# A change to a kernel

A Trainium2 kernel in raw Bass. Each change is traced through the code before it is run; then its result is given, and at the end why.

## The inputs

From the reference program:

~~~python
D_MODEL = 2048
BATCH = 1
SEQ = 512
DEPTH = 1
D_MIX = D_MODEL
W_POOL = D_MIX // 4
W_CONV = D_MIX // 4
W_DSA = D_MIX // 4
W_NSA = D_MIX - W_POOL - W_CONV - W_DSA
HEAD_DIM = 128
POOL_WINDOWS = (2, 4, 8, 16)
N_POOL_GROUPS = len(POOL_WINDOWS)
POOL_GROUP = W_POOL // N_POOL_GROUPS
CONV_WIDTH = 31
DSA_HEADS = W_DSA // HEAD_DIM
IDX_HEADS = 8
IDX_DIM = 64
DSA_TOPK_MAX = 256
NSA_HEADS = W_NSA // HEAD_DIM
NSA_CMP_BLOCK = 32
NSA_CMP_STRIDE = 16
NSA_SEL_BLOCK = 64
NSA_SEL_TOPK = 16
NSA_WINDOW = 512
Q_BLOCK = 128
D_FF = ((8 * D_MODEL + 3 * 256 - 1) // (3 * 256)) * 256
DN_ALPHA = (2 * DEPTH) ** 0.25
DN_BETA = (8 * DEPTH) ** -0.25
ATTN_SCALE = HEAD_DIM ** -0.5
IDX_SCALE = (IDX_HEADS * IDX_DIM) ** -0.5
IN_SIZES = (
    W_POOL,
    W_CONV, W_CONV,
    W_DSA, HEAD_DIM, HEAD_DIM,
    IDX_HEADS * IDX_DIM, IDX_DIM, IDX_HEADS,
    W_NSA,
    HEAD_DIM, HEAD_DIM,
    HEAD_DIM, HEAD_DIM,
    HEAD_DIM, HEAD_DIM,
    NSA_HEADS * 3,
)
def setup_inputs(seed: int = 0) -> dict:
    key = jax.random.key(seed)
    ks = jax.random.split(key, 24)
    L = DEPTH
    def nrm(k, shape, scale):
        return jax.random.normal(k, shape, jnp.float32) * scale
    return {
        'x': nrm(ks[0], (BATCH, SEQ, D_MODEL), 1.0),
        'w_in': nrm(ks[1], (L, D_MODEL, D_IN), D_MODEL ** -0.5),
        'w_out': nrm(ks[2], (L, D_MIX, D_MODEL), D_MIX ** -0.5 * DN_BETA),
        'pool_w': nrm(ks[3], (L, N_POOL_GROUPS, POOL_GROUP, POOL_GROUP), POOL_GROUP ** -0.5),
        'pool_scale': 1.0 + nrm(ks[4], (L, W_POOL), 0.1),
        'conv_w': nrm(ks[5], (L, CONV_WIDTH, W_CONV), CONV_WIDTH ** -0.5),
        'conv_b': nrm(ks[6], (L, W_CONV), 0.02),
        'conv_ln_g': 1.0 + nrm(ks[7], (L, W_CONV), 0.05),
        'conv_ln_b': nrm(ks[8], (L, W_CONV), 0.02),
        'conv_pw_w': nrm(ks[9], (L, W_CONV, W_CONV), W_CONV ** -0.5),
        'conv_pw_b': nrm(ks[10], (L, W_CONV), 0.02),
        'cmp_pos_k': nrm(ks[11], (L, NSA_CMP_BLOCK, HEAD_DIM), 0.1),
        'cmp_pos_v': nrm(ks[12], (L, NSA_CMP_BLOCK, HEAD_DIM), 0.1),
        'cmp_k_w1': nrm(ks[13], (L, NSA_CMP_BLOCK * HEAD_DIM, HEAD_DIM), (NSA_CMP_BLOCK * HEAD_DIM) ** -0.5),
        'cmp_k_w2': nrm(ks[14], (L, HEAD_DIM, HEAD_DIM), HEAD_DIM ** -0.5),
        'cmp_v_w1': nrm(ks[15], (L, NSA_CMP_BLOCK * HEAD_DIM, HEAD_DIM), (NSA_CMP_BLOCK * HEAD_DIM) ** -0.5),
        'cmp_v_w2': nrm(ks[16], (L, HEAD_DIM, HEAD_DIM), HEAD_DIM ** -0.5),
        'ln1_g': 1.0 + nrm(ks[17], (L, D_MODEL), 0.05),
        'ln1_b': nrm(ks[18], (L, D_MODEL), 0.02),
        'ln2_g': 1.0 + nrm(ks[19], (L, D_MODEL), 0.05),
        'ln2_b': nrm(ks[20], (L, D_MODEL), 0.02),
        'w_gate_up': nrm(ks[21], (L, D_MODEL, 2 * D_FF), D_MODEL ** -0.5),
        'w_down': nrm(ks[22], (L, D_FF, D_MODEL), D_FF ** -0.5 * DN_BETA),
    }
def setup_inputs(seed=0):
    import zlib
    import numpy as np
    out = dict(_drawn_inputs(seed))
    spreads = {}
    factors = {'conv_b': 8.0,
     'conv_ln_g': 6.256,
     'conv_ln_b': 24.303,
     'conv_pw_b': 8.0,
     'cmp_pos_k': 8.0,
     'cmp_pos_v': 7.445,
     'cmp_k_w1': 4.116,
     'cmp_k_w2': 4.119,
     'ln1_b': 2.731,
     'ln2_b': 2.875,
     'pool_scale': 3.813}
    for name, (base, spread) in spreads.items():
        noise = np.random.default_rng([zlib.crc32(name.encode()), seed]).standard_normal(out[name].shape)
        drawn = base * np.exp(spread * noise) if base else spread * noise
        out[name] = jnp.asarray(drawn.astype(out[name].dtype))
    for name, factor in factors.items():
        out[name] = (out[name] * factor).astype(out[name].dtype)
    return out
~~~

## The kernel

This version passes the check below. Parts that the changes do not touch are left out, as marked.

~~~python
from collections import namedtuple
from contextlib import ExitStack
import numpy as np
import concourse.bass as bass
from concourse import mybir
F32 = mybir.dt.float32
F32R = mybir.dt.float32r
ALU = mybir.AluOpType
ACT = mybir.ActivationFunctionType
AX = mybir.AxisListType
P = 128
SEQ = 512
D_MODEL = 2048
KT = D_MODEL // P
TT = SEQ // P
# ... lines 16 to 30 left out
SLAB = 2048
# ... lines 32 to 59 left out
X1_BANKS = [0, 1, 2, 3, 4, 5, 0, 1, 2, 3, 6, 7, 0, 1, 2, 3]
# ... lines 61 to 63 left out
GRAN = SLAB // 2
SHIFT = 8
HALF_TOKS = SEQ // 2
# ... lines 67 to 69 left out
S_ORDER = ("s1", "s2", "s4", "s3")
# ... lines 71 to 80 left out
def build(nc, x, x_t, w_in, w_out, pool_w, pool_scale, conv_w, conv_b, conv_ln_g, conv_ln_b, conv_pw_w,
          conv_pw_b, cmp_pos_k, cmp_pos_v, cmp_k_w1, cmp_k_w2, cmp_v_w1, cmp_v_w2, ln1_g, ln1_b,
          ln2_g, ln2_b, w_gate_up, w_down, out):
    with ExitStack() as ctx:
        def sb(name, shape, dt=F32, where=ctx):
            return where.enter_context(nc.sbuf_tensor(name, shape, dt))
        def sem(name):
            return ctx.enter_context(nc.semaphore(name))
        psum = ctx.enter_context(nc.psum_tensor("psum", [P, 8, SEQ], F32))
        eps = sb("eps", [P, 1])
        std = sb("std", [P, TT])
        w_room = sb("w_room", [P, 4 * SLAB + P + SHIFT], F32R)
        w_hi, w_lo = (w_room[:, SHIFT + at:SHIFT + at + 2 * SLAB].rearrange("p (s n) -> p s n", s=2)
                      for at in (0, 2 * SLAB + P))
        act = sb("act", [P, 2, KT, SEQ], F32R)
        act_hi, act_lo = act[:, 0, :, :], act[:, 1, :, :]
        raw = sb("raw", [P, 2, SLAB])
        stats = sb("stats", [P, TT, 4, 6])
        moments = sb("moments", [P, TT, 2])
        rstd = sb("rstd", [P, TT])
        shift = sb("shift", [P, TT])
        ident = sb("ident", [P, P])
        mixing = ExitStack()
        with mixing:
            def sbm(name, shape):
                return sb(name, shape, F32, mixing)
# ... lines 107 to 122 left out
            row_max = sbm("row_max", [P, RING])
            neg_max = sbm("neg_max", [P, RING])
            row_sum = sbm("row_sum", [P, RING])
            row_inv = sbm("row_inv", [P, RING])
            cmp_m = sbm("cmp_m", [P, 16])
            cmp_r = sbm("cmp_r", [P, 16])
        feed = ExitStack()
        feed_ctx = ctx.enter_context(feed)
# ... lines 131 to 145 stand in the diff
        first_norm = ExitStack()
# ... lines 147 to 152 stand in the diff
        ln2_gain = sb("ln2_gain", [P, D_MODEL], F32, feed)
        ln2_bias = sb("ln2_bias", [P, D_MODEL], F32, feed)
        gains, biases = (ln1_gain, ln2_gain), (ln1_bias, ln2_bias)
        x_raw = proj[:, 0:KT, :]
        vec_nat = sel[0:VEC_ROWS, 0:SEQ]
        pos_nat = sel[0:2 * CMP_BLOCK, SEQ:SEQ + P]
        later = cmp_p[:, 0:P]
        ones = cmp_p[:, P:2 * P]
# ... lines 161 to 167 left out
        spare_1, spare_2 = ((x_room[:, at:at + SLAB], x_room[:, at + SLAB:at + 2 * SLAB])
                            for at in (SHIFT, SHIFT + 2 * SLAB))
        late = [(x_room[:, at:at + GRAN], x_room[:, at + GRAN:at + 2 * GRAN]) for at in range(0, 8 * GRAN, 2 * GRAN)]
        raw_slot = [raw[:, i // 2, (i % 2) * GRAN:(i % 2 + 1) * GRAN] for i in range(4)] + \
            [raw_c[:, i, :] for i in range(2)]
        def ring_hi(at):
            r = at % 4
            return w_room[:, r * GRAN:r * GRAN + GRAN]
        def ring_lo(at):
            r = at % 4
            return w_room[:, P + (4 + r) * GRAN:P + (4 + r) * GRAN + GRAN]
        def h_part(j, part):
            return (h01, h23)[j // 2][:, part, j % 2, :]
        kh = KT // 2
        s_hi = {"s1": xs_1[:, :, 0, :], "s2": xs_2[:, :, 0, :], "s4": xs_4[:, :, 0, :],
# ... lines 183 to 189 stand in the diff
        hid = temps[:, 3:5, :].rearrange("p a n -> p (a n)")
        r1 = [psum[:, 4 + i, 0:HALF_TOKS] for i in range(2)]
        r2, r3 = psum[:, 6, 0:HALF_TOKS], psum[:, 7, 0:HALF_TOKS]
        pt_flat = pt[:, :, :].rearrange("p a b -> p (a b)")
        aux_weights = {"v0": proj[:, S_IQ:S_IQ + 4, :].rearrange("p k s -> p (k s)"), "v1": raw[:, 1, :],
                       "pool": pt_flat[:, 0:SEQ], "pw": pt_flat[:, SEQ:SEQ + SLAB]}
        raw_loaded = [sem(f"raw_loaded{i}") for i in range(2)]
        aux_loaded = {name: sem(f"aux_loaded_{name}") for name in aux_weights}
# ... lines 198 to 261 left out
        resid_loaded = sem("resid_loaded")
        ln_loaded = sem("ln_loaded")
        tile_done = sem("tile_done")
        tile_added = sem("tile_added")
        var_ready = sem("var_ready")
        std_done = sem("std_done")
        rstd_ready = sem("rstd_ready")
# ... lines 269 to 274 stand in the diff
        hid_ready = sem("hid_ready")
# ... lines 276 to 282 stand in the diff
        hi_ready = sem("hi_ready")
        lo_ready = sem("lo_ready")
        t_ready = sem("t_ready")
        gran_done = sem("gran_done")
        down_tile = sem("down_tile")
        tail_tile = sem("tail_tile")
        late_low = sem("late_low")
# ... lines 290 to 322 left out
        def _(sp):
            def load(slot, src, shape_k):
                dst = raw[:, slot, 0:shape_k * (SLAB // shape_k)].rearrange("p (k n) -> p k n", k=shape_k)
# ... lines 326 to 328 left out
            def half_slab(n, h):
                dst = raw[:, n, h * GRAN:(h + 1) * GRAN].rearrange("p (k n) -> p k n", n=P)
# ... lines 331 to 343 left out
            for n in (2, 3):
                sp.wait_ge(half_lo, n + 1)
                load(n % 2, win[:, :, C_IQ + n * P:C_IQ + (n + 1) * P], KT)
            sp.wait_ge(split_done, N_IKWG - 1)
            ikwg = raw[:, 0, 0:KT * (W_IKW + W_NG)].rearrange("p (k n) -> p k n", k=KT)
            nc.sync.dma_start(ikwg[:, :, 0:W_IKW], win[:, :, C_IK:C_IK + W_IKW]).then_inc(raw_loaded[0], 16)
            nc.sync.dma_start(ikwg[:, :, W_IKW:], win[:, :, C_NG:C_NG + W_NG]).then_inc(raw_loaded[0], 16)
            with sp.Fori(0, 4) as c:
                sp.wait_ge(split_done, 2 * c + (N_CONV - 1))
                load(1, win[:, :, bass.ds(c * P + C_G, P)], KT)
                sp.wait_ge(split_done, 2 * c + N_CONV)
                load(0, win[:, :, bass.ds(c * P + C_A, P)], KT)
            def pairs(count, first, column):
                with sp.Fori(0, count) as c:
                    sp.wait_ge(split_done, 2 * c + (first - 1))
                    load(1, win[:, :, bass.ds(c * (2 * P) + column, P)], KT)
                    sp.wait_ge(split_done, 2 * c + first)
                    load(0, win[:, :, bass.ds(c * (2 * P) + (column + P), P)], KT)
# ... lines 362 to 385 left out
            nc.sync.dma_start(acc[:, :, :], x_dram).then_inc(resid_loaded, 16)
            nc.sync.dma_start(ln1_gain[:, :], ln1_g.to_broadcast([P, D_MODEL])).then_inc(ln_loaded, 16)
            nc.sync.dma_start(ln1_bias[:, :], ln1_b.to_broadcast([P, D_MODEL])).then_inc(ln_loaded, 16)
# ... lines 389 to 392 left out
            def gate_up(first, chunk):
                for u in range(2):
                    sp.wait_ge(split_done, first + (u - 1))
                    load((u + 1) % 2, wgu[:, :, bass.ds(chunk * P + u * D_FF, P)], KT)
# ... lines 397 to 409 left out
            def load_down(slot, group, d):
                dst = raw_slot[slot].rearrange("p (k n) -> p k n", n=SEQ)
                n, half = d // 2, d % 2
                nc.sync.dma_start(dst, wdown[:, bass.ds(group * 4 + 2 * half, 2), n * SEQ:(n + 1) * SEQ])\
# ... lines 414 to 491 left out
            nc.sync.dma_start(ln2_gain[:, :], ln2_g.to_broadcast([P, D_MODEL])).then_inc(ln_loaded, 16)
            nc.sync.dma_start(ln2_bias[:, :], ln2_b.to_broadcast([P, D_MODEL])).then_inc(ln_loaded, 16)
            def store(i, ready, blocks):
                sp.wait_ge(y_ready[i], ready)
                cols = slice(blocks[0] * SEQ, (blocks[-1] + 1) * SEQ)
                nc.sync.dma_start(out_dram[:, i, cols], acc[:, i, cols]).then_inc(stored, 16)
# ... lines 498 to 503 left out
        def _(pool):
            nc.gpsimd.memset(ident[:, :], 0.0).then_inc(const_ready, 1)
            pool.wait_ge(const_ready, 1)
            nc.gpsimd.affine_select(out=ident[:, :], in_=ident[:, :], compare_op=ALU.not_equal, fill=1.0,
                                    base=0, pattern=[[-1, P]], channel_multiplier=1).then_inc(ident_ready, 1)
            def split(slot, loads, n, words=SLAB, dst=None, used=-1):
# ... lines 510 to 519 left out
                nc.gpsimd.tensor_tensor(lo, raw[:, slot, 0:words], hi.bitcast(F32), ALU.subtract)\
# ... lines 521 to 545 left out
            split(0, 48, N_IKWG, KT * (W_IKW + W_NG))
# ... lines 547 to 562 left out
            def split_piece(m, c):
                slot, cols = (m + 1) % 2, slice(c * SLAB // 4, (c + 1) * SLAB // 4)
# ... lines 565 to 571 left out
                nc.gpsimd.tensor_tensor(w_lo[:, slot, cols], raw[:, slot, cols],
                                        w_hi[:, slot, cols].bitcast(F32), ALU.subtract).then_inc(piece_lo, 1)
# ... lines 574 to 598 left out
            for piece in range(4):
                pool.wait_ge(hi_ready, first_tail + 2 * piece + 2)
                nc.gpsimd.tensor_tensor(late[piece][1], raw_slot[TAIL_SLOTS[4 + piece][0]],
                                        late[piece][0].bitcast(F32), ALU.subtract).then_inc(late_low, 1)
        @block.tensor
        def _(pe):
# ... lines 605 to 609 left out
            def feature_slab(bank, slot, ready, m=P):
                pe.wait_ge(split_done, ready)
                for k in range(KT):
                    cols = slice(k * m, (k + 1) * m)
                    mm = passes(psum[0:m, bank, :], w_hi[:, slot, cols], w_lo[:, slot, cols],
                                act_hi[:, k, :], act_lo[:, k, :], k == 0, k == KT - 1)
# ... lines 616 to 627 left out
            def part_slab(n, ks, done):
                for k in ks:
                    cols = slice(k * P, (k + 1) * P)
# ... lines 631 to 634 left out
                    mm = passes(psum[:, n % 2, :], w_hi[:, n % 2, cols], w_lo[:, n % 2, cols],
                                act_hi[:, k, :], act_lo[:, k, :], k == 0, k == KT - 1)
                if ks[-1] == KT - 1:
# ... lines 638 to 641 left out
            for n in range(2):
                part_slab(n, range(kh, KT), 2 + n)
            pe.wait_ge(bank_free[0], 1)
            part_slab(2, range(0, kh), 4)
            part_slab(2, range(kh, KT), 5)
# ... lines 647 to 649 left out
            for c in range(4):
                nc.tensor.transpose(psum[:, 7, c * VEC_ROWS:(c + 1) * VEC_ROWS],
                                    sel[0:VEC_ROWS, c * P:(c + 1) * P], ident[0:VEC_ROWS, 0:VEC_ROWS])
            nc.tensor.transpose(psum[:, 7, 4 * VEC_ROWS:4 * VEC_ROWS + 2 * CMP_BLOCK], pos_nat,
                                ident[0:2 * CMP_BLOCK, 0:2 * CMP_BLOCK]).then_inc(vec_t, 1)
# ... lines 655 to 657 left out
            for i in range(TT):
                mm = nc.tensor.transpose(psum[:, 6, i * width:(i + 1) * width],
                                         proj[0:width, S_IKWG, i * P:(i + 1) * P], ident[0:width, 0:width])
            mm.then_inc(iwg_t, 1)
            pe.wait_ge(ik_dup, 16)
            for e in range(3 * IDX_HEADS):
# ... lines 664 to 666 left out
                half = slice(64 * (h % 2), 64 * (h % 2) + 64)
                keys = proj[0:64, S_IKWG, 0:(i + 1) * P] if h % 2 == 0 else ik_high[:, 0:(i + 1) * P]
                nc.tensor.matmul(psum[:, 2 + e % 4, 0:(i + 1) * P], proj[half, S_IQ + h // 2, i * P:(i + 1) * P],
# ... lines 670 to 676 left out
            for v, slot in enumerate((S_DV, S_SV, S_WV)):
                copied(pe, SLAB_OF[slot])
                for j in range(TT):
                    mm = nc.tensor.transpose(psum[:, 4 + v, j * P:(j + 1) * P], proj[:, slot, j * P:(j + 1) * P],
                                             ident[:, :])
# ... lines 682 to 731 left out
            for kv in range(2):
                pe.wait_ge(cmp_pre_ready, kv + 1)
                mm = nc.tensor.matmul(psum[:, 0, P + kv * CMP_BLOCK:P + kv * CMP_BLOCK + N_CMP],
                                      cmp_pre[:, kv * P:(kv + 1) * P], ident[0:N_CMP, 0:N_CMP],
# ... lines 736 to 759 left out
            def turn(g):
# ... lines 761 to 766 left out
                for j in range(i + 1):
                    mm = nc.tensor.transpose(psum[:, 4 + g % 2, j * P:(j + 1) * P],
                                             proj[:, T_SLOTS[g % RING], j * P:(j + 1) * P], ident[:, :])
# ... lines 770 to 788 left out
            def out_tile(n, part, i, slab, last=None):
                toks, out_ap = slice(i * P, (i + 1) * P), psum[:, 4 * (n % 2) + i, :]
                w_h, w_l = slab
                for k in range(4):
                    t, cols = 4 * part + k, slice(k * SEQ, (k + 1) * SEQ)
# ... lines 794 to 798 left out
            for g in range(TURN_LAG, N_TILES + WEIGH_LAG):
# ... lines 800 to 815 left out
                if g == HEADS * TT:
                    pe.wait_ge(cmp_prob, 1)
                    for h in range(HEADS):
                        if h >= 2:
                            pe.wait_ge(cmp_t_ready, h - 1)
                        for i in range(TT):
                            e = h * TT + i
                            mm = nc.tensor.matmul(psum[0:N_CMP, h % 2, i * P:(i + 1) * P],
                                                  cmp_p[:, e * N_CMP:(e + 1) * N_CMP], ident[:, :],
# ... lines 825 to 843 left out
                mm = out_tile(3, 0, i, ring(FF0 - 4))
            mm.then_inc(slab_done, 1)
            def turn_x1(i):
                pe.wait_ge(x1_ready[i], 1)
                for q in range(4):
                    e = 4 * i + q
                    if e in (10, 11):
# ... lines 851 to 856 stand in the diff
                        mm = nc.tensor.transpose(psum[:, X1_BANKS[e], k * P:(k + 1) * P],
                                                 acc[:, i, (4 * q + k) * P:(4 * q + k + 1) * P], ident[:, :])
                    mm.then_inc(x1_t, 1)
            for i in range(TT):
                if i >= 2:
                    turn_x1(i - 2)
                parts = [(1, spare_2), (2, spare_1), (3, ring(FF0 - 3))]
                if i == TT - 1:
                    parts = parts[2:] + parts[:2]
                for e, (part, slab) in enumerate(parts):
                    if i == 0:
                        pe.wait_ge(split_done, FF0 - 3 + part)
                    mm = out_tile(3, part, i, slab, last=e == 2)
                    if i == TT - 1:
# ... lines 871 to 890 stand in the diff
                    pe.wait_ge(split_done, FF0 + 1 + u)
                    for k in range(KT):
                        cols = slice(k * P, (k + 1) * P)
                        mm = passes(psum[:, 4 + u, toks], w_hi[:, 1 - u, cols], w_lo[:, 1 - u, cols],
# ... lines 895 to 912 stand in the diff
            early, after = slice(0, HALF_TOKS), slice(HALF_TOKS, SEQ)
            def product(ch, e, out_ap, mov_hi, mov_lo, opens):
                pe.wait_ge(lo_ready, ch.q + e + 1)
                stat_hi, stat_lo = ring_hi(ch.at + e), ring_lo(ch.at + e)
                for k in range(kh):
                    cols = slice(k * P, (k + 1) * P)
                    nc.tensor.matmul(out_ap, stat_hi[:, cols], mov_hi[:, k, :], start=opens and k == 0, stop=False,
                                     skip_group_check=not opens)
                    nc.tensor.matmul(out_ap, stat_hi[:, cols], mov_lo[:, k, :], start=False, stop=False,
                                     skip_group_check=not opens)
                    mm = nc.tensor.matmul(out_ap, stat_lo[:, cols], mov_hi[:, k, :], start=False, stop=k == kh - 1,
                                          skip_group_check=not opens)
                mm.then_inc(gran_done, 1)
            def chunk(ch, first=False):
                pe.wait_ge(c11_done, ch.m + 1)
# ... lines 928 to 946 stand in the diff
                pe.wait_ge(p67_copied, ch.m + 1)
                product(ch, 6, r2, act_hi[:, kh:KT, after], act_lo[:, kh:KT, after], False)
            def down_products(i, k, stat, w_h, w_l, col):
                toks, cols, out_ap = slice(i * P, (i + 1) * P), slice(col * SEQ, (col + 1) * SEQ), psum[:, stat, :]
                nc.tensor.matmul(out_ap, h_part(k, 0)[:, toks], w_h[:, cols], start=k == 0, stop=False)
                nc.tensor.matmul(out_ap, h_part(k, 1)[:, toks], w_h[:, cols], start=False, stop=False)
                return nc.tensor.matmul(out_ap, h_part(k, 0)[:, toks], w_l[:, cols], start=False, stop=k == 3)
            def down(g, pieces, ahead=0):
                for d in pieces:
                    n, half = d // 2, d % 2
# ... lines 957 to 959 left out
                    for i in range(TT):
                        if half == 0:
                            pe.wait_ge(tile_added, g * 16 + (4 * n + TILES0 + 12 + i + 1 + 16 * ahead))
                        for k in (2 * half, 2 * half + 1):
# ... lines 964 to 966 left out
                        elif half == 1:
# ... lines 968 to 1009 left out
        def _(act):
            def half_high(n, h):
                at = slice(h * GRAN, (h + 1) * GRAN)
                nc.scalar.copy(w_hi[:, n % 2, at], raw[:, n % 2, at]).then_inc(half_hi, 1)
            for j in range(4):
# ... lines 1015 to 1017 left out
                for k in range(4 * j, 4 * j + 4):
                    nc.scalar.copy(act_hi[:, k, :], x_raw[:, k, :]).then_inc(xt_hi, 1)
# ... lines 1020 to 1072 left out
            for v, slot in enumerate((S_DV, S_SV, S_WV)):
                act.wait_ge(v_t, v + 1)
                nc.scalar.copy(proj[:, slot, :], psum[:, 4 + v, :]).then_inc(v_nat, 1)
            for kv in range(2):
                act.wait_ge(aux_used, 2 * kv + 2)
                nc.scalar.copy(cmp_pre[:, kv * P:(kv + 1) * P], psum[0:N_CMP, kv, 0:P]).then_inc(cmp_pre_ready, 1)
# ... lines 1079 to 1113 left out
            for h in range(HEADS):
                cols = slice(h * TT * N_CMP, (h + 1) * TT * N_CMP)
                nc.scalar.activation(cmp_p[:, cols], cmp_p[:, cols], ACT.Exp, scale=SLOPES_NSA[h])\
                    .then_inc(cmp_exp, 1)
            def turned(g):
# ... lines 1119 to 1123 left out
                nc.scalar.copy(dst, psum[:, 4 + g % 2, 0:(i + 1) * P].rearrange("p (b s) -> p b s", s=P))\
                    .then_inc(pt_ready, 1)
            def head_out(u):
                if closes_head(u):
                    o = head_of(u)
                    act.wait_ge(pv_done, u + 1)
                    nc.scalar.copy(act_hi[:, MIX_ORDER[8 + o], :], psum[:, 6 + o % 2, :]).then_inc(mix_hi, 1)
# ... lines 1131 to 1136 left out
                    head_out((g - OUT_LAG) // TT)
            def deviation(i, half):
                act.wait_ge(var_ready, TT * half + i + 1)
                nc.scalar.activation(std[:, i:i + 1], moments[:, i, 1:2], ACT.Sqrt, bias=eps[:, :])\
                    .then_inc(std_done, 1)
            def x1_high(i):
                for q in range(4):
                    e = 4 * i + q
# ... lines 1145 to 1150 stand in the diff
                x1_high(i - 1)
            x1_high(TT - 1)
            def gate(j):
                act.wait_ge(slab_done, FF0 + 2 + j)
                if j == 1:
# ... lines 1156 to 1166 stand in the diff
                nc.scalar.copy(ring_hi(at), src).then_inc(hi_ready, 1)
            def chunk_high(ch, e):
                if e == 0:
                    act.wait_ge(block_loaded[2 + ch.par], ch.k1)
                elif e in (1, 2):
                    act.wait_ge(t_ready, ch.m * 4 + e)
                elif e == 3:
                    act.wait_ge(block_loaded[4], ch.k2)
# ... lines 1175 to 1184 left out
            def tail_high(d):
# ... lines 1186 to 1189 left out
                else:
                    nc.scalar.copy(late[d - 4][0], raw_slot[slot]).then_inc(hi_ready, 1)
# ... lines 1192 to 1194 left out
            def early_high(h, ready):
                act.wait_ge(h1_ready, ready)
                nc.scalar.copy(h_part(h, 0)[:, 0:HALF_TOKS], p6_temp).then_inc(hid_hi, 1)
            def after_high(h, ready):
                act.wait_ge(h2_ready, ready)
                nc.scalar.copy(h_part(h, 0)[:, HALF_TOKS:SEQ], p67_temp).then_inc(hid_hi, 1)
            def chunk(ch, following, earlier=None, held=False):
                act.wait_ge(gran_done, ch.q + 1)
                nc.scalar.copy(p1_temp[ch.par], r1[ch.par]).then_inc(p1_copied, 1)
# ... lines 1204 to 1207 left out
                nc.scalar.copy(p5_temp, r3).then_inc(p5_copied, 1)
# ... lines 1209 to 1211 left out
                nc.scalar.copy(p6_temp, r2).then_inc(p6_copied, 1)
# ... lines 1213 to 1217 left out
                nc.scalar.copy(p67_temp, r2).then_inc(p67_copied, 1)
# ... lines 1219 to 1227 left out
                nc.scalar.activation(p1_temp[ch.par], p1_temp[ch.par], ACT.Silu).then_inc(g2_ready, 1)
                following(3)
            def down(g, held, following):
                for d in range(8):
                    act.wait_ge(gran_done, g * PER_GROUP + (DOWN_AT + d + 1))
                    if d < 4:
                        down_high(g, d + 4)
                    else:
# ... lines 1236 to 1253 stand in the diff
            residual(2)
            residual(3)
            act.wait_ge(slab_done, FF0 + 4)
            chunk_high(c2, 2)
            chunk_high(c2, 3)
            act.wait_ge(h2_ready, 1)
            nc.scalar.copy(h_part(1, 0)[:, 0:HALF_TOKS], p6_temp).then_inc(hid_hi, 1)
            s_high_parts(3)
# ... lines 1262 to 1276 left out
        def _(ve):
# ... lines 1278 to 1282 left out
            def half_low(n, h, count):
                at = slice(h * GRAN, (h + 1) * GRAN)
                ve.wait_ge(half_hi, count)
                nc.vector.tensor_tensor(w_lo[:, n % 2, at], raw[:, n % 2, at], w_hi[:, n % 2, at].bitcast(F32),
                                        ALU.subtract).then_inc(half_lo, 1)
            for j in range(4):
                half_low(j % 2, j // 2, j + 1)
                for k in range(4 * j, 4 * j + 4):
                    ve.wait_ge(xt_hi, k + 1)
                    nc.vector.tensor_tensor(act_lo[:, k, :], x_raw[:, k, :], act_hi[:, k, :].bitcast(F32), ALU.subtract)\
# ... lines 1293 to 1317 left out
            for e in range(3 * IDX_HEADS):
# ... lines 1319 to 1323 left out
                if h > 0:
                    ve.wait_ge(relu_used, e)
                    nc.vector.scalar_tensor_tensor(out=score, in0=relu_ring[:, e % 6, 0:w], scalar=weight,
                                                   in1=score, op0=ALU.mult, op1=ALU.add).then_inc(relu_used, 1)
# ... lines 1328 to 1331 left out
            for i in range(1, TT):
# ... lines 1333 to 1337 left out
                link(nc.vector.tensor_tensor(diagonal, diagonal, later[:, :], ALU.add))
# ... lines 1339 to 1343 left out
                link(nc.vector.tensor_tensor(score, score, dist[:, SEQ - w:SEQ], ALU.add))
            for c in range(4):
# ... lines 1346 to 1349 left out
                link(nc.vector.tensor_scalar(y[:, 1:], h_in[:, 0:SEQ - 1], vecs[:, c, tap:tap + 1],
                                             vecs[:, c, V_CB:V_CB + 1], ALU.mult, ALU.add))
                for tap in range(CONV_WIDTH - 2):
                    s = CONV_WIDTH - 1 - tap
                    link(nc.vector.scalar_tensor_tensor(out=y[:, s:], in0=h_in[:, 0:SEQ - s],
                                                        scalar=vecs[:, c, tap:tap + 1], in1=y[:, s:],
                                                        op0=ALU.mult, op1=ALU.add))
# ... lines 1357 to 1359 left out
                nc.vector.scalar_tensor_tensor(out=proj[:, CONV_OUT[c], :], in0=h_in, scalar=vecs[:, c, tap:tap + 1],
                                               in1=y, op0=ALU.mult, op1=ALU.add).then_inc(conv_out, 1)
            for g in range(4):
# ... lines 1363 to 1367 left out
                for s in range(g + 1):
                    step, dst = 2 ** s, bufs[s % 2]
                    nc.vector.tensor_copy(dst[:, 0:step], src[:, 0:step])
                    link(nc.vector.tensor_tensor(dst[:, step:], src[:, step:], src[:, 0:SEQ - step], ALU.add))
# ... lines 1372 to 1375 left out
                link(nc.vector.tensor_tensor(u[:, 0:win - 1], head, u[:, 0:win - 1], ALU.subtract))
                nc.vector.scalar_tensor_tensor(out=u[:, win - 1:], in0=src[:, win - 1:], scalar=1.0 / win,
                                               in1=u[:, win - 1:], op0=ALU.mult, op1=ALU.subtract)\
# ... lines 1379 to 1381 left out
            link(nc.vector.tensor_tensor(tmp_a, proj[:, CONV_OUT[0], :], proj[:, CONV_OUT[1], :], ALU.add))
            link(nc.vector.tensor_tensor(tmp_a, tmp_a, proj[:, CONV_OUT[2], :], ALU.add))
            nc.vector.tensor_tensor(tmp_a, tmp_a, proj[:, CONV_OUT[3], :], ALU.add).then_inc(channel_sum, 1)
            ve.wait_ge(mean_done, 1)
            for c in range(4):
                y = proj[:, CONV_OUT[c], :]
                nc.vector.tensor_tensor(y, y, psum[:, 2, :], ALU.subtract).then_inc(centred, 1)
            for c in range(1, 4):
                ve.wait_ge(squared, c + 1)
                ins = nc.vector.tensor_tensor(squares[:, 0, :], squares[:, 0, :], squares[:, c, :], ALU.add)
# ... lines 1392 to 1396 left out
            for kv, slot in enumerate((S_CK, S_CV)):
# ... lines 1398 to 1400 left out
                for a in range(2):
                    rows = slice(CMP_STRIDE * a, CMP_STRIDE * (a + 1))
                    at = pos[:, kv * CMP_BLOCK + CMP_STRIDE * a:kv * CMP_BLOCK + CMP_STRIDE * (a + 1)]
                    nc.vector.tensor_tensor(dst[:, rows, 0:N_CMP], src[:, :, a:a + N_CMP],
                                            at.unsqueeze(2).to_broadcast([P, CMP_STRIDE, N_CMP]),
                                            ALU.add).then_inc(blk_ready, 1)
# ... lines 1407 to 1413 left out
            def mix_lo(m, bank, **affine):
                lo, hi = act_lo[:, MIX_ORDER[m], :], act_hi[:, MIX_ORDER[m], :].bitcast(F32)
                ve.wait_ge(mix_hi, m + 1)
                if affine:
                    ins = nc.vector.scalar_tensor_tensor(out=lo, in0=psum[:, bank, :], in1=hi, op1=ALU.subtract,
                                                         **affine)
                else:
                    ins = nc.vector.tensor_tensor(lo, psum[:, bank, :], hi, ALU.subtract)
                ins.then_inc(mix_split, 1)
            def branch_lo(m):
# ... lines 1424 to 1426 left out
                else:
                    mix_lo(m, MIX_BANKS[m], scalar=vecs[:, chunk - 4, V_PB:V_PB + 1], op0=ALU.add)
            def add_distance(g):
# ... lines 1430 to 1438 left out
                nc.vector.tensor_tensor_reduce(out=proj[:, T_SLOTS[g % RING], 0:w], in0=psum[:, 2 + g % 2, 0:w], in1=d,
                                               scale=1.0, scalar=PICKED, op0=ALU.add, op1=ALU.max,
# ... lines 1441 to 1471 left out
            link(nc.vector.tensor_tensor(flat, psum[:, 0, 0:16 * N_CMP].rearrange("p (h e) -> p h e", h=HEADS),
                                         cmp_dist[:, :].unsqueeze(1).to_broadcast([P, HEADS, TT * N_CMP]), ALU.add))
            link(nc.vector.tensor_reduce(cmp_m[:, :], rows, AX.X, ALU.max))
            link(nc.vector.tensor_scalar(cmp_m[:, :], cmp_m[:, :], 0.1 * MASKED, None, ALU.max))
            nc.vector.tensor_tensor(rows, rows, cmp_m[:, :].unsqueeze(2).to_broadcast([P, 16, N_CMP]), ALU.subtract)\
# ... lines 1477 to 1479 left out
            def compressed_probs():
                ve.wait_ge(cmp_exp, HEADS)
                link(nc.vector.tensor_reduce(cmp_r[:, :], rows, AX.X, ALU.add))
# ... lines 1483 to 1505 left out
            def add_out(n, i):
                cols = acc[:, i, n * SEQ:(n + 1) * SEQ]
                tile_ready(ve, n, N_IN + 4 * n + 3, i)
                nc.vector.scalar_tensor_tensor(out=cols, in0=cols, scalar=ALPHA, in1=psum[:, 4 * (n % 2) + i, :],
                                               op0=ALU.mult, op1=ALU.add).then_inc(tile_added, 1)
                ve.wait_ge(tile_added, TILES0 + 4 * n + i + 1)
                link(nc.vector.bn_stats(stats[:, i, n, :], cols))
            def add_down(g, n, i):
                cols = acc[:, i, n * SEQ:(n + 1) * SEQ]
# ... lines 1515 to 1518 left out
                nc.vector.tensor_tensor(cols, cols, psum[:, i, :], ALU.add).then_inc(tile_added, 1)
            def add_tail(i, n, bank, tiles, count):
                cols = acc[:, i, n * SEQ:(n + 1) * SEQ]
                ve.wait_ge(tail_tile, tiles)
                nc.vector.tensor_tensor(cols, cols, psum[:, bank, :], ALU.add).then_inc(tile_added, 1)
# ... lines 1524 to 1528 left out
            def rstd_of(i, half):
                ve.wait_ge(std_done, TT * half + i + 1)
# ... lines 1531 to 1534 left out
            def centre(i, cols, count, half):
                ve.wait_ge(var_ready, count)
                y = acc[:, i, cols]
                link(nc.vector.scalar_tensor_tensor(out=y, in0=y, scalar=moments[:, i, 0:1],
                                                    in1=gains[half][:, cols], op0=ALU.subtract, op1=ALU.mult))
            def scale_and_shift(i, cols, count, done, half):
                ve.wait_ge(rstd_ready, count)
                y = acc[:, i, cols]
                nc.vector.scalar_tensor_tensor(out=y, in0=y, scalar=rstd[:, i:i + 1], in1=biases[half][:, cols],
                                               op0=ALU.mult, op1=ALU.add).then_inc(done[i], 1)
            def x1_split(i):
                for q in range(4):
                    e = 4 * i + q
                    here = (slice(None), slice(4 * q, 4 * q + 4), slice(i * P, (i + 1) * P))
                    ve.wait_ge(x1_hi, e + 1)
                    nc.vector.tensor_tensor(act_lo[here],
                                            psum[:, X1_BANKS[e], :].rearrange("p (k s) -> p k s", k=4),
                                            act_hi[here].bitcast(F32), ALU.subtract).then_inc(x1_lo, 1)
            ve.wait_ge(resid_loaded, 16)
            for n in range(3):
                for i in range(TT):
                    add_out(n, i)
            ve.wait_ge(ln_loaded, 32)
            for i in range(TT):
                add_out(3, i)
                moments_of(i)
                centre(i, slice(0, D_MODEL), i + 1, 0)
                rstd_of(i, 0)
                scale_and_shift(i, slice(0, D_MODEL), i + 1, x1_ready, 0)
# ... lines 1564 to 1584 stand in the diff
            def chunk_low(ch, e):
                b11, b12, b22, b21 = raw_slot[2 + ch.par], raw_slot[ch.par], raw_slot[4], raw_slot[5]
                low(ch.q + e, ring_hi(ch.at + e), ring_lo(ch.at + e), (b11, b11, b11, b22, b12, b21, b11)[e])
                if e == 0:
                    ve.wait_ge(block_loaded[ch.par], ch.k1)
                    nc.vector.tensor_tensor(b11, b12, b11, ALU.subtract).then_inc(t_ready, 1)
                elif e == 1:
                    ve.wait_ge(block_loaded[4], ch.k2)
                    nc.vector.tensor_tensor(b11, b22, b11, ALU.subtract).then_inc(t_ready, 1)
                    nc.vector.tensor_tensor(b12, b22, b12, ALU.subtract).then_inc(t_ready, 1)
                elif e == 2:
                    ve.wait_ge(block_loaded[5], ch.k2)
                    nc.vector.tensor_tensor(b11, b21, b11, ALU.subtract).then_inc(t_ready, 1)
# ... lines 1598 to 1600 left out
            def tail_low(d):
                hi, lo = ring_hi(CHUNK_AT[1] + 7 + d), ring_lo(CHUNK_AT[1] + 7 + d)
                ve.wait_ge(hi_ready, first_tail + 2 * d + 1)
                nc.vector.tensor_tensor(lo, raw_slot[TAIL_SLOTS[d][0]], hi.bitcast(F32), ALU.subtract)\
                    .then_inc(lo_ready, 1)
            def early_low(h, count):
                ve.wait_ge(hid_hi, count)
                nc.vector.tensor_tensor(h_part(h, 1)[:, 0:HALF_TOKS], p6_temp,
                                        h_part(h, 0)[:, 0:HALF_TOKS].bitcast(F32), ALU.subtract).then_inc(hid_lo, 1)
            def after_low(h, count):
                ve.wait_ge(hid_hi, count)
                nc.vector.tensor_tensor(h_part(h, 1)[:, HALF_TOKS:SEQ], p67_temp,
                                        h_part(h, 0)[:, HALF_TOKS:SEQ].bitcast(F32), ALU.subtract).then_inc(hid_lo, 1)
            def chunk(ch, following, earlier=None, held=False):
# ... lines 1615 to 1621 left out
                nc.vector.tensor_tensor(p6_temp, p6_temp, p1, ALU.add).then_inc(p16_ready, 1)
# ... lines 1623 to 1625 left out
                nc.vector.tensor_tensor(p6_temp, r3, p6_temp, ALU.add).then_inc(c12_done, 1)
                following(0)
                ve.wait_ge(p67_copied, ch.m + 1)
                nc.vector.tensor_tensor(p67_temp, p67_temp, p1, ALU.add).then_inc(p167_ready, 1)
                ve.wait_ge(p5_copied, ch.m + 1)
                ve.wait_ge(p167_ready, ch.m + 1)
                nc.vector.tensor_tensor(p67_temp, p67_temp, p5_temp, ALU.add).then_inc(c22_ready, 1)
# ... lines 1633 to 1638 left out
                nc.vector.tensor_tensor(p1, r2, p1, ALU.add).then_inc(c21_done, 1)
# ... lines 1640 to 1645 left out
            def down(g, held, following):
                ve.wait_ge(scaled, TT)
                for d in range(8):
                    if d % 2 == 1:
                        for i in range(TT):
                            add_down(g, d // 2, i)
                    if d < 4:
                        down_low(g, d + 4)
                    else:
# ... lines 1655 to 1676 stand in the diff
            ve.wait_ge(slab_done, FF0 + 4)
            ve.wait_ge(silu_done, 2)
            ve.wait_ge(hid_lo, 2)
            nc.vector.tensor_tensor(hid, psum[:, 7, :], silu_g, ALU.mult).then_inc(h2_ready, 1)
            ve.wait_ge(h2_ready, 1)
            nc.vector.sem_inc(c12_done, 1)
            nc.vector.sem_inc(c21_done, 1)
            chunk_low(c2, 2)
            chunk_low(c2, 3)
            s_low_parts(3)
# ... lines 1687 to 1700 left out
            for e in range(16):
# ... lines 1702 to 1705 left out
                if n == 3:
                    moments_of(i)
                    width = SEQ if i == TT - 1 else D_MODEL
                    for at in range(0, D_MODEL, width):
                        cols = slice(at, at + width)
# ... lines 1711 to 1717 left out
def kernel(**inputs):
# ... lines 1719 to 1722 left out
    by_feature = inputs["x"][0].T.reshape(KT, P, SEQ).transpose(1, 0, 2)
# ... lines 1724 to 1728 left out
    out = nc.dram_tensor("out", (1, SEQ, D_MODEL), F32, kind="ExternalOutput").ap()
# ... lines 1730 to 1732 left out
~~~

## The check

Each version is built for the chip and then run in the instruction-level simulator with its race detector on. The run must end, and the outputs must be finite and agree with the reference within bounds. A version can fail by a data race, a semaphore race, a deadlock, NaN or inf, wrong values, a read of memory that it has not written, or a refusal by the build. The simulator fills memory that was never written with NaN and refuses most reads of bytes that still belong to an earlier tile.

## Change 1, to the kernel above

~~~diff
--- before.py
+++ after.py
@@ -131,15 +131,19 @@
         acc = sb("acc", [P, TT, D_MODEL], F32, feed)
         raw_c = sb("raw_c", [P, 2, GRAN], F32, feed)
         temps = sb("temps", [P, 5, HALF_TOKS], F32, feed)
+        a12_scope = ExitStack()
+        with a12_scope:
+            a12 = sb("a12", [P, KT // 2, HALF_TOKS], F32, a12_scope)
         h01 = sb("h01", [P, 2, 2, SEQ], F32R, feed)
-        s_scope = ExitStack()
-        with s_scope:
-            s_nat = sb("s_nat", [P, 2, GRAN], F32, s_scope)
+        a11_scope = ExitStack()
+        with a11_scope:
+            a11 = sb("a11", [P, KT // 2, HALF_TOKS], F32, a11_scope)
         h23 = sb("h23", [P, 2, 2, SEQ], F32R, feed)
-        s2_scope = ExitStack()
-        with s2_scope:
-            below_s2 = sb("below_s2", [P, 2 * SLAB + SHIFT], F32, s2_scope)
-            s2_nat = sb("s2_nat", [P, 2, GRAN], F32, s2_scope)
+        a2_scope = ExitStack()
+        with a2_scope:
+            below_a2 = sb("below_a2", [P, 2 * SLAB + SHIFT], F32, a2_scope)
+            a21 = sb("a21", [P, KT // 2, HALF_TOKS], F32, a2_scope)
+            a22 = sb("a22", [P, KT // 2, HALF_TOKS], F32, a2_scope)
         x_room = sb("x_room", [P, 4 * SLAB + SHIFT], F32R, feed)
         xs_1, xs_2 = (x_room[:, SHIFT + at:SHIFT + at + 2 * SLAB].rearrange("p (k a n) -> p k a n", a=2, n=HALF_TOKS)
                       for at in (0, 2 * SLAB))
@@ -147,6 +151,9 @@
         with first_norm:
             ln1_gain = sb("ln1_gain", [P, D_MODEL], F32, first_norm)
             ln1_bias = sb("ln1_bias", [P, D_MODEL], F32, first_norm)
+        s2_scope = ExitStack()
+        with s2_scope:
+            s2 = sb("s2", [P, KT // 2, HALF_TOKS], F32, s2_scope)
         s4_scope = ExitStack()
         with s4_scope:
             xs_4 = sb("xs_4", [P, KT // 2, 2, HALF_TOKS], F32R, s4_scope)
@@ -183,7 +190,7 @@
                 "s3": act_hi[:, 0:kh, HALF_TOKS:SEQ]}
         s_lo_part = {"s1": xs_1[:, :, 1, :], "s2": xs_2[:, :, 1, :], "s4": xs_4[:, :, 1, :],
                      "s3": act_lo[:, 0:kh, HALF_TOKS:SEQ]}
-        s_source = {"s1": s_nat, "s2": s2_nat, "s4": s_nat, "s3": s_nat}
+        s_source = {"s1": a22, "s2": s2, "s4": a12, "s3": a11}
         p1_temp = [temps[:, i, :] for i in range(2)]
         p5_temp, p6_temp, p67_temp = (temps[:, i, :] for i in (2, 3, 4))
         silu_g = temps[:, 1:3, :].rearrange("p a n -> p (a n)")
@@ -269,6 +276,7 @@
         x1_ready = [sem(f"x1_ready{i}") for i in range(TT)]
         x1_t = sem("x1_t")
         x1_hi = sem("x1_hi")
+        x1_kept = sem("x1_kept")
         x1_lo = sem("x1_lo")
         scaled = sem("scaled")
         silu_done = sem("silu_done")
@@ -276,7 +284,6 @@
         hid_hi = sem("hid_hi")
         hid_lo = sem("hid_lo")
         s_natural = sem("s_natural")
-        s_t = sem("s_t")
         s_high = sem("s_high")
         s_low = sem("s_low")
         block_loaded = [sem(f"block_loaded{i}") for i in range(6)]
@@ -851,6 +858,7 @@
                         pe.wait_ge(tile_added, TILES0 + 12 + (e - 8) + 1)
                     elif e >= 6:
                         pe.wait_ge(x1_lo, e - 5)
+                        pe.wait_ge(x1_kept, e - 5)
                     elif e >= 4:
                         pe.wait_ge(tile_added, TILES0 + 12 + (e - 4) + 1)
                     for k in range(4):
@@ -871,20 +879,10 @@
                         mm.then_inc(slab_done, 1)
                     elif e == 2:
                         mm.then_inc(tile_done, 1)
-            def turn_s(e):
-                source = s_source[S_ORDER[e]]
-                for t in range(2):
-                    pe.wait_ge(s_natural, 2 * e + t + 1)
-                    for q in range(2):
-                        b = 2 * t + q
-                        if e > 0:
-                            pe.wait_ge(s_low, 4 * (e - 1) + b + 1)
-                        for k in range(4):
-                            mm = nc.tensor.transpose(psum[:, b, k * P:(k + 1) * P],
-                                                     source[:, t, (4 * q + k) * P:(4 * q + k + 1) * P], ident[:, :])
-                        mm.then_inc(s_t, 1)
             for half in range(2):
                 pe.wait_ge(x1_lo, 8 * half + 8)
+                if half == 0:
+                    pe.wait_ge(x1_kept, 8)
                 toks = slice(half * half_toks, (half + 1) * half_toks)
                 for v in range(2):
                     u = v if half == 0 else 1 - v
@@ -895,18 +893,15 @@
                                     act_hi[:, k, toks], act_lo[:, k, toks], k == 0, k == KT - 1)
                         if half == 0 and (v, k) in ((0, 1), (1, KT // 2 - 1)):
                             turn_x1(2 + v)
-                        if half == 1 and v == 1 and k == KT // 2 - 1:
-                            turn_s(0)
                     if half == 1:
                         mm.then_inc(slab_done, 1)
+            pe.wait_ge(x1_kept, 4 * TT)
             for u in range(2):
                 pe.wait_ge(split_done, FF0 + 3 + u)
                 for k in range(KT):
                     cols = slice(k * P, (k + 1) * P)
                     mm = passes(psum[:, 6 + u, :], w_hi[:, u, cols], w_lo[:, u, cols],
                                 act_hi[:, k, :], act_lo[:, k, :], k == 0, k == KT - 1)
-                    if (u, k) in ((0, 1), (0, 12), (1, 3)):
-                        turn_s({(0, 1): 1, (0, 12): 2, (1, 3): 3}[u, k])
                 mm.then_inc(slab_done, 1)
             pe.wait_ge(hid_ready, 1)
             nc.tensor.sem_inc(c11_done, 2)
@@ -928,19 +923,19 @@
                 product(ch, 0, r1[ch.par], act_hi[:, 0:kh, early], act_lo[:, 0:kh, early], True)
                 pe.wait_ge(c12_done, ch.m + 1)
                 if first:
-                    pe.wait_ge(s_low, 4)
+                    pe.wait_ge(s_low, 2)
                 product(ch, 1, r3, s_hi["s1"], s_lo_part["s1"], True)
                 pe.wait_ge(c21_done, ch.m + 1)
                 if first:
-                    pe.wait_ge(s_low, 8)
+                    pe.wait_ge(s_low, 4)
                 product(ch, 2, r2, s_hi["s2"], s_lo_part["s2"], True)
                 pe.wait_ge(p5_copied, ch.m + 1)
                 if first:
-                    pe.wait_ge(s_low, 12)
+                    pe.wait_ge(s_low, 6)
                 product(ch, 3, r3, s_hi["s4"], s_lo_part["s4"], False)
                 pe.wait_ge(p6_copied, ch.m + 1)
                 if first:
-                    pe.wait_ge(s_low, 16)
+                    pe.wait_ge(s_low, 8)
                 product(ch, 4, r2, s_hi["s3"], s_lo_part["s3"], False)
                 pe.wait_ge(p1_copied, ch.m + 1)
                 product(ch, 5, r1[ch.par], act_hi[:, kh:KT, early], act_lo[:, kh:KT, early], False)
@@ -1145,6 +1140,11 @@
                     act.wait_ge(x1_t, e + 1)
                     nc.scalar.copy(act_hi[:, 4 * q:4 * q + 4, i * P:(i + 1) * P],
                                    psum[:, X1_BANKS[e], :].rearrange("p (k s) -> p k s", k=4)).then_inc(x1_hi, 1)
+                for q in range(4):
+                    kept = ((a11, a12), (a21, a22))[i // 2][q // 2]
+                    nc.scalar.copy(kept[:, 4 * (q % 2):4 * (q % 2) + 4, (i % 2) * P:(i % 2 + 1) * P],
+                                   psum[:, X1_BANKS[4 * i + q], :].rearrange("p (k s) -> p k s", k=4))\
+                        .then_inc(x1_kept, 1)
             deviation(0, 0)
             for i in range(1, TT):
                 deviation(i, 0)
@@ -1156,11 +1156,13 @@
                     act.wait_ge(hid_ready, 1)
                 nc.scalar.activation(silu_g, psum[:, 4 + 2 * j, :], ACT.Silu).then_inc(silu_done, 1)
             def s_high_parts(e):
-                for b in range(4):
-                    t, q = b // 2, b % 2
-                    act.wait_ge(s_t, 4 * e + b + 1)
-                    nc.scalar.copy(s_hi[S_ORDER[e]][:, 4 * q:4 * q + 4, t * P:(t + 1) * P],
-                                   psum[:, b, :].rearrange("p (k s) -> p k s", k=4)).then_inc(s_high, 1)
+                name = S_ORDER[e]
+                act.wait_ge(s_natural, (2, 6, 8, 6)[e])
+                if e in (1, 2):
+                    act.wait_ge(s_low, 2 * e)
+                for t in range(2):
+                    ks = slice(4 * t, 4 * t + 4)
+                    nc.scalar.copy(s_hi[name][:, ks, :], s_source[name][:, ks, :]).then_inc(s_high, 1)
             def residual(i):
                 nc.scalar.mul(acc[:, i, :], acc[:, i, :], ALPHA).then_inc(scaled, 1)
             def high(at, src):
@@ -1236,18 +1238,16 @@
                         following(d - 4)
                 early_high(held.h, held.m + 1)
                 after_high(held.h, held.m + 2)
+            s_high_parts(0)
+            s_high_parts(1)
             gate(0)
-            s_high_parts(0)
+            s_high_parts(2)
             act.wait_ge(hid_ready, 1)
+            act.wait_ge(s_low, 6)
             nc.scalar.copy(h_part(0, 0), hid).then_inc(hid_hi, 2)
-            act.wait_ge(s_t, 8)
-            act.wait_ge(s_natural, 6)
-            s_high_parts(1)
-            s_high_parts(2)
             gate(1)
             c2 = chunk_of(0, 0)
             chunk_high(c2, 0)
-            act.wait_ge(s_natural, 8)
             residual(0)
             residual(1)
             chunk_high(c2, 1)
@@ -1564,21 +1564,18 @@
                 if i > 0:
                     x1_split(i - 1)
             x1_split(TT - 1)
-            def combine(e, out_nat, in0, in1, op):
+            def combine(e, out, in0, in1, op):
                 for t in range(2):
-                    nc.vector.tensor_tensor(out_nat[:, t, :], in0(t), in1(t), op).then_inc(s_natural, 1)
-            def first_half(i):
-                return acc[:, i, 0:GRAN]
-            def second_half(i):
-                return acc[:, i, GRAN:D_MODEL]
+                    ks = slice(4 * t, 4 * t + 4)
+                    nc.vector.tensor_tensor(out[:, ks, :], in0[:, ks, :], in1[:, ks, :], op).then_inc(s_natural, 1)
+                ve.wait_ge(s_natural, 2 * e + 2)
             def s_low_parts(e):
                 name = S_ORDER[e]
-                for b in range(4):
-                    t, q = b // 2, b % 2
-                    here = (slice(None), slice(4 * q, 4 * q + 4), slice(t * P, (t + 1) * P))
-                    ve.wait_ge(s_high, 4 * e + b + 1)
-                    nc.vector.tensor_tensor(s_lo_part[name][here], psum[:, b, :].rearrange("p (k s) -> p k s", k=4),
-                                            s_hi[name][here].bitcast(F32), ALU.subtract).then_inc(s_low, 1)
+                for t in range(2):
+                    ks = slice(4 * t, 4 * t + 4)
+                    ve.wait_ge(s_high, 2 * e + t + 1)
+                    nc.vector.tensor_tensor(s_lo_part[name][:, ks, :], s_source[name][:, ks, :],
+                                            s_hi[name][:, ks, :].bitcast(F32), ALU.subtract).then_inc(s_low, 1)
             def low(q, hi, lo, src):
                 ve.wait_ge(hi_ready, q + 1)
                 nc.vector.tensor_tensor(lo, src, hi.bitcast(F32), ALU.subtract).then_inc(lo_ready, 1)
@@ -1655,22 +1652,19 @@
                         following(d - 4)
                 early_low(held.h, held.m * 2 + 5)
                 after_low(held.h, held.m * 2 + 6)
-            combine(0, s_nat, lambda t: first_half(2 + t), lambda t: second_half(2 + t), ALU.add)
-            ve.wait_ge(s_natural, 2)
-            combine(1, s2_nat, lambda t: s_nat[:, t, :], first_half, ALU.subtract)
+            ve.wait_ge(x1_kept, 4 * TT)
+            combine(0, a22, a21, a22, ALU.add)
+            combine(1, s2, a22, a11, ALU.subtract)
+            combine(2, a11, a11, a21, ALU.subtract)
+            combine(3, a12, a12, s2, ALU.subtract)
             s_low_parts(0)
-            ve.wait_ge(s_t, 4)
-            ve.wait_ge(s_natural, 4)
-            combine(2, s_nat, second_half, lambda t: s2_nat[:, t, :], ALU.subtract)
+            s_low_parts(1)
             ve.wait_ge(slab_done, FF0 + 2)
             ve.wait_ge(silu_done, 1)
             nc.vector.tensor_tensor(hid, psum[:, 5, :], silu_g, ALU.mult).then_inc(hid_ready, 1)
-            s_low_parts(1)
+            s_low_parts(2)
             ve.wait_ge(hid_hi, 2)
             nc.vector.tensor_tensor(h_part(0, 1), hid, h_part(0, 0).bitcast(F32), ALU.subtract).then_inc(hid_lo, 2)
-            ve.wait_ge(s_t, 12)
-            combine(3, s_nat, first_half, lambda t: first_half(2 + t), ALU.subtract)
-            s_low_parts(2)
             c2 = chunk_of(0, 0)
             chunk_low(c2, 0)
             chunk_low(c2, 1)
~~~

### Trace

1. Hunks in order.
- Allocations: `a12` under `h01`, `a11` under `h23`, `below_a2`/`a21`/`a22` under `x_room`, `s2` after `first_norm` and before `xs_4`.
- `s_source`: s1 from `a22`, s2 from `s2`, s4 from `a12`, s3 from `a11`.
- Semaphores: `x1_kept` added, `s_t` removed.
- PE: `turn_x1` also waits on `x1_kept`. `turn_s` and its calls go. Waits for `x1_kept` 8 and 16 are added. The `s_low` thresholds 4/8/12/16 become 2/4/6/8.
- ScalarE: four extra PSUM copies per token tile, a new `s_high_parts`, a new order around `gate(0)`, and the `s_natural` 8 wait before `residual` goes.
- VectorE: `combine` works on the kept tiles, with a new order, and `s_low_parts` reads SBUF.

2. Sizes. `a12` and `a11` take 8·256·4 = 8192 B. `h01` and `h23` take 2·2·512·4 = 8192 B, so each overlay is exact. Under `x_room`: 4104 words of `below_a2`, then `a21` at 4104..6152 and `a22` at 6152..8200, where `x_room` also ends. `xs_1` is words 8..4104 and `xs_2` is 4104..8200. `s2` covers the old `ln1_gain` and the first half of `xs_4`. The peak does not grow.

3. Algebra. `kept = ((a11, a12), (a21, a22))[i // 2][q // 2]`: token tiles 0,1 give `a11` (k 0..7) and `a12` (k 8..15); tiles 2,3 give `a21` and `a22`. For i=0,q=0 the slice is k 0..3, tokens 0..127; for i=2,q=3 it is `a22` k 4..7, tokens 0..127; for i=3,q=3 it is `a22` k 4..7, tokens 128..255. Every element is written by count 16. The old sums were s1 = late low + late high, s2 = s1 − early low, s4 = early high − s2, s3 = early low − late low. The new ones are a21+a22, a22−a11, a12−s2, a11−a21. They match, and `s_source` maps s4 to `a12` and s3 to `a11`, though the combine order is s3 then s4.

4. Does `turn_x1` overwrite a bank before its kept copy? `X1_BANKS` is 0,1,2,3,4,5,0,1,2,3,6,7,0,1,2,3. e=6 reuses bank 0 of e=0 and needs kept 1: e−5 = 1. e=9 reuses bank 3 of e=3 and needs 4: 4. e=12 follows e=6 in bank 0: 7. e=15 follows e=9 in bank 3: 10. e=10,11 enter banks 6,7 after output tiles. Banks 4,5 (e=4,5) go to half 0 after `pe.wait_ge(x1_kept, 8)`. Banks 6,7 go to the second pair after `x1_kept, 4 * TT`. No early overwrite.

5. Can those waits lock? `x1_high(0)` needs `x1_t` 1..4 from `turn_x1(0)`, then gives kept 1..4. `turn_x1(1)` needs at most kept 2. `turn_x1(2)` needs 3 and 4, also met by tile 0. Half 0 needs 8, after `turn_x1(1)`; `turn_x1(3)` inside half 0 needs 10 at most, and `turn_x1(2)` precedes it. The wait for 16 stands after both turns. None waits on its own successor.

6. Are the kept buffers free when written? Tiles 2,3 write words of `spare_2`. PE reads `spare_2` last in `out_tile(3, 1, 3, ...)`, before `turn_x1(2)`; matmuls complete in program order, and the copy waits on that turn's `x1_t`. `a11`/`a12` are written once tile 0's x1 exists, which needs the complete mixed output. The mixing buffers' exact addresses are left out.

7. Combines. VectorE waits `x1_kept, 4 * TT`. Each combine ends in `ve.wait_ge(s_natural, 2 * e + 2)`: 2, 4, 6, 8. So the in-place `a22` is complete before `combine(1)` reads it, and `a11` is read by `combine(1)` before `combine(2)` overwrites it. `s2` replaces `ln1_gain`, last used by the `centre` of tile 3, which precedes `x1_ready[3]` and so kept 16.

8. ScalarE overlays. e=0 writes `xs_1` after `s_natural` 2, touching no kept tile. e=1 writes `xs_2` over `a21`/`a22`: `a21` is last read by `combine(2)`, count 6; `a22` by `s_low_parts(0)`, count 2. Both are waited for, and low count 2 implies the two high copies. e=2 writes `xs_4` over `s2`: last reads are `combine(3)` (8) and `s_low_parts(1)` (4). Both waits are there. e=3 stands behind `slab_done, FF0 + 4`, so PE is finished with the `act_hi` region it overwrites.

9. `h01` over `a12`: the copy to `h_part(0, 0)` follows `act.wait_ge(s_low, 6)`. The VectorE write of `h_part(0, 1)` waits `hid_hi` 2, hence later still. `h23` over `a11`: the last read is s_low 8, and product 4 waits on 8 before the products that complete the first chunk's c11, on which its hidden values rest.

10. Cycle across the two engines? ScalarE: high 0; high 1 (needs low 2); `gate(0)`; high 2 (needs natural 8, low 4); `hid_ready`; low 6. VectorE: combines; low 0; low 1; `silu_done` 1; `hid_ready`; low 2. Low 0 gives 2, low 1 gives 4 with no need of `gate(0)`, `silu_done` comes before high 2, and low 6 needs only high 6. It runs through. Product thresholds 2/4/6/8 match two increments per part.

11. `residual` lost its `s_natural` wait. `combine` no longer reads `acc`; its remaining readers are the PE turns, finished at `x1_t` 16, which `x1_high(3)` awaited. Closed.

12. PSUM reads of two engines. The first ScalarE copy raises `x1_hi`, which releases VectorE's read of the bank in `x1_split`; ScalarE then reads that bank again for `kept`. No semaphore orders these two reads. The Trainium skill's PSUM page says ScalarE and VectorE reads of one bank and quadrant in the same cycle collide. The bytes cannot differ by order, so this is a fault only if reads against reads are judged. As to timing, tile 3: at about 570 ns per ScalarE copy and 660 ns per VectorE one, the low read of bank 0 covers 0..660 and its kept copy starts near 1710; bank 3's low read ends near 2640 and its kept copy starts near 3420. For tile 0, VectorE has two 2048-wide passes after `var_ready` 2, so its split comes late and could meet a kept copy. The exposure stays open.

13. Operands. Kept copies are fp32 PSUM to SBUF; `combine` and the lows take two SBUF tensors starting at partition 0; no GpSimd operand is in PSUM. These are legal.

14. Weighing. Counts, overlays and algebra agree, and no cycle appears. The riskiest new write is `xs_2` over `a21`/`a22`, closed by the `s_natural` 6 and `s_low` 2 waits. The one remaining danger is the unordered pair of reads of one PSUM bank, which would be met first, as B. As neither read alters the data and the copies are mostly staggered, a pass is the likelier forecast.

Verdict before the run: it passes the check (chance of passing: 64 in 100).

### Result

The version failed with a data race.

~~~text
PsumBankConflict: PSUM bank conflict (core 0): DVE READ(psum) and the earlier Activation READ(psum) both use PSUM bank 0, partitions 0-31, and nothing orders them: the earlier instruction is Activation instruction #216 and engine DVE is only synchronized with Activation instructions through #212.
Prior Instruction I-6290 : ACT TensorCopy out=[dt.float32@a11_set:[[2048, 128], [256, 4], [1, 128]]] in=[dt.float32@psum_set:[[4096, 128], [1, 512]]]  update:S[x1_kept]++1
Current Instruction I-8087 : DVE TensorTensor wait:S[x1_hi]>=1 out=[dt.float32r@act_set+8192:[[16384, 128], [512, 4], [1, 128]]] in=[dt.float32@psum_set:[[4096, 128], [1, 512]], dt.float32@act_set:[[16384, 128], [512, 4], [1, 128]]] op=AluOpType.subtract  update:S[x1_lo]++1
~~~

## Trying a fix

Step 12 found it: `x1_split` waits on `x1_hi` 1 (#212), so its bank 0 read is unordered against kept copy #216, which raises `x1_kept`. A repair must order every such pair; waiting on `x1_kept` in `x1_split` covers all sixteen.

~~~diff
--- before.py
+++ after.py
@@ -1548,4 +1548,5 @@
                     here = (slice(None), slice(4 * q, 4 * q + 4), slice(i * P, (i + 1) * P))
                     ve.wait_ge(x1_hi, e + 1)
+                    ve.wait_ge(x1_kept, e + 1)
                     nc.vector.tensor_tensor(act_lo[here],
                                             psum[:, X1_BANKS[e], :].rearrange("p (k s) -> p k s", k=4),
~~~

Each VectorE read of a turned bank now follows both ScalarE reads of it. The new risk is a deadlock: kept copies of tile i wait for nothing beyond what that tile's high copies already waited for, its four turns among it, and those turns wait for low counts of earlier tiles only, at most 2, 4 and 10, so no cycle forms. Space and counts stay as they were. What remains is a second fault behind this one, for instance an overlay on mixing buffers whose lines are left out. Chance of passing: 83 in 100.

The patched version passed the check.

The run confirms that the added wait orders the pairs and that no second fault fails the check; it was not run on a chip. It cures the fault, giving up VectorE's splitting while ScalarE still copies the same tile's highs. The forecast's "those turns wait for low counts of earlier tiles only" is false: e = 4, 5, 10 and 11 wait for `tile_added`. PE's `x1_kept` waits look redundant beside its `x1_lo` waits.

## Why change 1 failed

The rule that decides the case is in the message and in the Trainium skill's PSUM page: two engines may not read one bank and quadrant at once, and reads against reads count, raise an error and mostly return wrong data. Before the change ScalarE read each turned bank once, and that read itself raised `x1_hi`, so `x1_split` followed the only other reader. A chip would be harmed whenever the reads overlap, and in the failing version nothing prevents that. That they overlap in this kernel is not shown by a run.

The trace in hindsight. Step 12 found the pair and stated "No semaphore orders these two reads", then went wrong with "this is a fault only if reads against reads are judged". The PSUM page includes reads against reads, and the check runs with a race detector on. The timing estimate could not help, since staggered copies are not ordered ones. "The bytes cannot differ by order" was false comfort, since the page reports wrong data for colliding reads. Step 14 then ranked a certain missing order as a mere danger and forecast a pass.

Step 4 closed overwrites by PE only, which is a different question; its arithmetic holds. Step 9 is loose: it places the writes of `h23` after the last read of `a11` by way of product 4's wait for `s_low` 8, and the chunk lines that would tie those writes to that product are partly left out.

To carry over. When a change adds a PSUM read, for instance after the read whose semaphore releases another engine, check that every other engine's access to that bank and quadrant is ordered after the new read, or the new read after it; reads against reads count, and estimated timing orders nothing.
